# Last layer's output tail: the final two output units, the closing RMS norm, the transposes and the output scaling, reworked by token halves

A Trainium2 kernel in raw Bass, reviewed for correctness before it was run.

## The reference

~~~python
import jax, jax.numpy as jnp
from jax import lax
import numpy as np
D_MODEL = 1024
BATCH = 1
SEQ = 512
DEPTH = 2
CHUNK = 64
Q_BLOCK = 128
NORM_EPS = 1e-6
ROPE_THETA = 500000.0
A_HEADS = 8
A_KV_HEADS = 2
A_HEAD_DIM = 64
IDX_HEADS = 4
IDX_DIM = 64
TOPK_MAX = 256
ROT_DIM = A_HEAD_DIM // 4
B_HEADS = 8
B_HEAD_DIM = 64
B_LEFT_CHUNKS = 8
B_MAX_REL = 128
C_HEADS = 4
C_HEAD_DIM = 128
C_CONV = 4
A_WIDTH = A_HEADS * A_HEAD_DIM
A_KV_WIDTH = A_KV_HEADS * A_HEAD_DIM
B_WIDTH = B_HEADS * B_HEAD_DIM
C_WIDTH = C_HEADS * C_HEAD_DIM
BRANCH_WIDTH = 512
N_BRANCH = 3
IN_SPLITS = (A_WIDTH, A_KV_WIDTH, A_KV_WIDTH, IDX_HEADS * IDX_DIM, IDX_DIM, IDX_HEADS, A_WIDTH,
             B_WIDTH, B_WIDTH, B_WIDTH, B_WIDTH,
             C_WIDTH, C_WIDTH, C_WIDTH, C_HEADS, C_HEADS, C_WIDTH, C_WIDTH,
             N_BRANCH * D_MODEL)
IN_WIDTH = sum(IN_SPLITS)
kernel_name = 'hybrid_dsa_chunkattn_mlstm_block'
def rms_norm(x, g):
    xf = x.astype(jnp.float32)
    y = xf * lax.rsqrt(jnp.mean(xf * xf, axis=-1, keepdims=True) + NORM_EPS)
    return (y * g.astype(jnp.float32)).astype(x.dtype)
def rope_tables(S):
    half = ROT_DIM // 2
    inv_freq = 1.0 / (ROPE_THETA ** (jnp.arange(half, dtype=jnp.float32) * 2.0 / ROT_DIM))
    ang = jnp.arange(S, dtype=jnp.float32)[:, None] * inv_freq[None, :]
    return jnp.cos(ang), jnp.sin(ang)
def partial_rope(x, cos, sin):
    half = ROT_DIM // 2
    xf = x.astype(jnp.float32)
    x1 = xf[..., :half]
    x2 = xf[..., half:ROT_DIM]
    c = cos[:, None, :]
    s = sin[:, None, :]
    return jnp.concatenate([x1 * c - x2 * s, x2 * c + x1 * s, xf[..., ROT_DIM:]], axis=-1).astype(x.dtype)
def causal_depthwise_conv(x, w, b):
    K, C = w.shape
    y = lax.conv_general_dilated(x, w[:, None, :].astype(x.dtype), window_strides=(1,), padding=[(K - 1, 0)],
                                 dimension_numbers=('NWC', 'WIO', 'NWC'), feature_group_count=C)
    return y + b.astype(x.dtype)
def indexer_sparse_attention(q, k, v, iq, ik, iw):
    B, S = q.shape[0], q.shape[1]
    n_sel = min(TOPK_MAX, S // 4)
    nqb = S // Q_BLOCK
    G = A_HEADS // A_KV_HEADS
    scale = A_HEAD_DIM ** -0.5
    key_chunk = jnp.arange(S) // CHUNK
    iw = iw.astype(jnp.float32) * (IDX_DIM ** -0.5 * IDX_HEADS ** -0.5)
    def to_blocks(t):
        return jnp.swapaxes(t.reshape((B, nqb, Q_BLOCK) + t.shape[2:]), 0, 1)
    def one_block(args):
        qb, iqb, iwb, blk = args
        q_chunk = (blk * Q_BLOCK + jnp.arange(Q_BLOCK)) // CHUNK
        logits = jnp.einsum('bqhd,bsd->bqhs', iqb, ik, preferred_element_type=jnp.float32)
        score = jnp.einsum('bqhs,bqh->bqs', jax.nn.relu(logits), iwb)
        admissible = key_chunk[None, :] <= q_chunk[:, None]
        score = jnp.where(admissible[None], score, -jnp.inf)
        _, sel = lax.top_k(score, n_sel)
        sel_valid = key_chunk[sel] <= q_chunk[None, :, None]
        k_sel = jax.vmap(lambda kb, ib: kb[ib])(k, sel)
        v_sel = jax.vmap(lambda vb, ib: vb[ib])(v, sel)
        qg = qb.reshape(B, Q_BLOCK, A_KV_HEADS, G, A_HEAD_DIM)
        s = jnp.einsum('bqhgd,bqnhd->bhgqn', qg, k_sel, preferred_element_type=jnp.float32) * scale
        s = jnp.where(sel_valid[:, None, None], s, -jnp.inf)
        p = jax.nn.softmax(s, axis=-1).astype(v.dtype)
        o = jnp.einsum('bhgqn,bqnhd->bqhgd', p, v_sel)
        return o.reshape(B, Q_BLOCK, A_WIDTH)
    out = lax.map(one_block, (to_blocks(q), to_blocks(iq), to_blocks(iw), jnp.arange(nqb)))
    return jnp.swapaxes(out, 0, 1).reshape(B, S, A_WIDTH)
def chunked_relpos_attention(q, k, v, rel_bias):
    B, S = q.shape[0], q.shape[1]
    nc = S // CHUNK
    pad = B_LEFT_CHUNKS * CHUNK
    band = pad + CHUNK
    scale = B_HEAD_DIM ** -0.5
    kp = jnp.pad(k, ((0, 0), (pad, 0), (0, 0), (0, 0)))
    vp = jnp.pad(v, ((0, 0), (pad, 0), (0, 0), (0, 0)))
    rel = (pad + jnp.arange(CHUNK))[:, None] - jnp.arange(band)[None, :]
    bias = rel_bias.astype(jnp.float32)[:, jnp.clip(rel, -B_MAX_REL, B_MAX_REL) + B_MAX_REL]
    qc = jnp.swapaxes(q.reshape(B, nc, CHUNK, B_HEADS, B_HEAD_DIM), 0, 1)
    def one_chunk(args):
        qb, c = args
        start = c * CHUNK
        kb = lax.dynamic_slice_in_dim(kp, start, band, axis=1)
        vb = lax.dynamic_slice_in_dim(vp, start, band, axis=1)
        key_pos = start - pad + jnp.arange(band)
        s = jnp.einsum('bqhd,bkhd->bhqk', qb, kb, preferred_element_type=jnp.float32) * scale + bias[None]
        s = jnp.where((key_pos >= 0)[None, None, None, :], s, -jnp.inf)
        p = jax.nn.softmax(s, axis=-1).astype(v.dtype)
        o = jnp.einsum('bhqk,bkhd->bqhd', p, vb)
        return o.reshape(B, CHUNK, B_WIDTH)
    out = lax.map(one_chunk, (qc, jnp.arange(nc)))
    return jnp.swapaxes(out, 0, 1).reshape(B, S, B_WIDTH)
def mlstm_chunkwise(q, k, v, i_pre, f_pre, o_pre):
    B, S = q.shape[0], q.shape[1]
    nc = S // CHUNK
    H, d = C_HEADS, C_HEAD_DIM
    def chunks(t):
        t = t.astype(jnp.float32).reshape((B, nc, CHUNK) + t.shape[2:])
        return jnp.moveaxis(t, 3, 1)
    qc = chunks(q) * (d ** -0.5)
    kc = chunks(k)
    vc = chunks(v)
    ig = chunks(i_pre)
    log_f = jax.nn.log_sigmoid(chunks(f_pre))
    b = jnp.cumsum(log_f, axis=-1)
    g = b[..., -1]
    w_log = g[..., None] - b + ig
    m_loc = jnp.max(w_log, axis=-1)
    w = jnp.exp(w_log - m_loc[..., None])
    kv = jnp.einsum('bhcl,bhcld,bhcle->bhcde', w, kc, vc)
    ksum = jnp.einsum('bhcl,bhcld->bhcd', w, kc)
    def step(carry, xs):
        C, n, m = carry
        kv_c, ks_c, g_c, ml_c = xs
        m_new = jnp.maximum(g_c + m, ml_c)
        a = jnp.exp(g_c + m - m_new)
        bb = jnp.exp(ml_c - m_new)
        C_new = a[..., None, None] * C + bb[..., None, None] * kv_c
        n_new = a[..., None] * n + bb[..., None] * ks_c
        return (C_new, n_new, m_new), (C, n, m)
    init = (jnp.zeros((B, H, d, d), jnp.float32), jnp.zeros((B, H, d), jnp.float32), jnp.zeros((B, H), jnp.float32))
    xs = (jnp.moveaxis(kv, 2, 0), jnp.moveaxis(ksum, 2, 0), jnp.moveaxis(g, 2, 0), jnp.moveaxis(m_loc, 2, 0))
    _, (C_prev, n_prev, m_prev) = lax.scan(step, init, xs)
    C_prev = jnp.moveaxis(C_prev, 0, 2)
    n_prev = jnp.moveaxis(n_prev, 0, 2)
    m_prev = jnp.moveaxis(m_prev, 0, 2)
    causal = jnp.tril(jnp.ones((CHUNK, CHUNK), dtype=bool))
    D = jnp.where(causal, b[..., :, None] - b[..., None, :] + ig[..., None, :], -jnp.inf)
    m_inter = b + m_prev[..., None]
    m_row = jnp.maximum(m_inter, jnp.max(D, axis=-1))
    inter_scale = jnp.exp(m_inter - m_row)
    s_qk = jnp.einsum('bhcld,bhcsd->bhcls', qc, kc) * jnp.exp(D - m_row[..., None])
    num = jnp.einsum('bhcls,bhcse->bhcle', s_qk, vc) + inter_scale[..., None] * jnp.einsum('bhcld,bhcde->bhcle', qc, C_prev)
    den = jnp.sum(s_qk, axis=-1) + inter_scale * jnp.einsum('bhcld,bhcd->bhcl', qc, n_prev)
    h = num / jnp.maximum(jnp.abs(den), jnp.exp(-m_row))[..., None]
    h = jnp.moveaxis(h, 1, 3).reshape(B, S, H, d)
    return jax.nn.sigmoid(o_pre.astype(jnp.float32)) * h
def head_layer_norm(h, w):
    mu = jnp.mean(h, axis=-1, keepdims=True)
    hc = h - mu
    y = hc * lax.rsqrt(jnp.mean(hc * hc, axis=-1, keepdims=True) + NORM_EPS)
    return y.reshape(h.shape[0], h.shape[1], -1) * w.astype(jnp.float32)
def hybrid_layer(x, cos, sin, norm_g, w_in, b_in, f_bias, conv_w, conv_b, rel_bias, c_norm_w, w_branch, w_out):
    B, S, _ = x.shape
    h = rms_norm(x, norm_g)
    proj = jnp.einsum('bsd,de->bse', h, w_in) + b_in
    offsets = np.cumsum(IN_SPLITS)[:-1].tolist()
    (a_q, a_k, a_v, i_q, i_k, i_w, a_z, b_q, b_k, b_v, b_z,
     c_q, c_k, c_v, c_i, c_f, c_o, c_z, gates) = jnp.split(proj, offsets, axis=-1)
    a_q = partial_rope(a_q.reshape(B, S, A_HEADS, A_HEAD_DIM), cos, sin)
    a_k = partial_rope(a_k.reshape(B, S, A_KV_HEADS, A_HEAD_DIM), cos, sin)
    a_v = a_v.reshape(B, S, A_KV_HEADS, A_HEAD_DIM)
    i_q = partial_rope(i_q.reshape(B, S, IDX_HEADS, IDX_DIM), cos, sin)
    i_k = partial_rope(i_k.reshape(B, S, 1, IDX_DIM), cos, sin)[:, :, 0]
    y_a = indexer_sparse_attention(a_q, a_k, a_v, i_q, i_k, i_w)
    y_b = chunked_relpos_attention(b_q.reshape(B, S, B_HEADS, B_HEAD_DIM), b_k.reshape(B, S, B_HEADS, B_HEAD_DIM),
                                   b_v.reshape(B, S, B_HEADS, B_HEAD_DIM), rel_bias)
    qk = jax.nn.silu(causal_depthwise_conv(jnp.concatenate([c_q, c_k], axis=-1), conv_w, conv_b))
    c_q, c_k = jnp.split(qk, 2, axis=-1)
    y_c = mlstm_chunkwise(c_q.reshape(B, S, C_HEADS, C_HEAD_DIM), c_k.reshape(B, S, C_HEADS, C_HEAD_DIM),
                          c_v.reshape(B, S, C_HEADS, C_HEAD_DIM), c_i, c_f + f_bias,
                          c_o.reshape(B, S, C_HEADS, C_HEAD_DIM))
    y_c = head_layer_norm(y_c, c_norm_w).astype(x.dtype)
    branches = jnp.stack([y_a * jax.nn.silu(a_z), y_b * jax.nn.silu(b_z), y_c * jax.nn.silu(c_z)], axis=2)
    y = jnp.einsum('bsnw,nwd->bsnd', branches, w_branch)
    gate = jax.nn.sigmoid(gates.reshape(B, S, N_BRANCH, D_MODEL))
    merged = jnp.sum(gate * y, axis=2)
    return x + jnp.einsum('bsd,de->bse', merged, w_out)
def setup_inputs(seed: int = 0) -> dict:
    key = jax.random.key(seed)
    ks = jax.random.split(key, 13)
    f32 = jnp.float32
    x = jax.random.normal(ks[0], (BATCH, SEQ, D_MODEL), f32)
    norm_g = 1.0 + 0.01 * jax.random.normal(ks[1], (DEPTH, D_MODEL), f32)
    w_in = jax.random.normal(ks[2], (DEPTH, D_MODEL, IN_WIDTH), f32) * D_MODEL ** -0.5
    b_in = 0.01 * jax.random.normal(ks[3], (DEPTH, IN_WIDTH), f32)
    f_bias = jax.random.uniform(ks[4], (DEPTH, C_HEADS), f32, 3.0, 6.0)
    conv_w = jax.random.normal(ks[5], (DEPTH, C_CONV, 2 * C_WIDTH), f32) * C_CONV ** -0.5
    conv_b = 0.01 * jax.random.normal(ks[6], (DEPTH, 2 * C_WIDTH), f32)
    rel_bias = 0.1 * jax.random.normal(ks[7], (DEPTH, B_HEADS, 2 * B_MAX_REL + 1), f32)
    c_norm_w = 1.0 + 0.01 * jax.random.normal(ks[8], (DEPTH, C_WIDTH), f32)
    w_branch = jax.random.normal(ks[9], (DEPTH, N_BRANCH, BRANCH_WIDTH, D_MODEL), f32) * BRANCH_WIDTH ** -0.5
    w_out = jax.random.normal(ks[10], (DEPTH, D_MODEL, D_MODEL), f32) * D_MODEL ** -0.5
    final_g = 1.0 + 0.01 * jax.random.normal(ks[11], (D_MODEL,), f32)
    return {'x': x, 'norm_g': norm_g, 'w_in': w_in, 'b_in': b_in, 'f_bias': f_bias, 'conv_w': conv_w,
            'conv_b': conv_b, 'rel_bias': rel_bias, 'c_norm_w': c_norm_w, 'w_branch': w_branch,
            'w_out': w_out, 'final_g': final_g}
def reference(x, norm_g, w_in, b_in, f_bias, conv_w, conv_b, rel_bias, c_norm_w, w_branch, w_out, final_g):
    cos, sin = rope_tables(x.shape[1])
    for l in range(DEPTH):
        x = hybrid_layer(x, cos, sin, norm_g[l], w_in[l], b_in[l], f_bias[l], conv_w[l], conv_b[l],
                         rel_bias[l], c_norm_w[l], w_branch[l], w_out[l])
    return rms_norm(x, final_g)
_drawn_inputs = setup_inputs
def setup_inputs(seed=0):
    import zlib
    import numpy as np
    out = dict(_drawn_inputs(seed))
    spreads = {}
    factors = {'norm_g': 4.762, 'conv_b': 8.0, 'rel_bias': 8.0, 'c_norm_w': 8.0, 'final_g': 5.656}
    for name, (base, spread) in spreads.items():
        noise = np.random.default_rng([zlib.crc32(name.encode()), seed]).standard_normal(out[name].shape)
        drawn = base * np.exp(spread * noise) if base else spread * noise
        out[name] = __import__('jax').numpy.asarray(drawn.astype(out[name].dtype))
    for name, factor in factors.items():
        out[name] = (out[name] * factor).astype(out[name].dtype)
    return out
~~~

## The kernel before

This version passed the check below.

Parts that the change does not touch are left out, as marked.

~~~python
from contextlib import ExitStack
import concourse.bass as bass
from concourse import mybir
F32 = mybir.dt.float32
F32R = mybir.dt.float32r
BF16 = mybir.dt.bfloat16
ALU = mybir.AluOpType
ACT = mybir.ActivationFunctionType
P = 128
DEPTH, SEQ, D = 2, 512, 1024
NT = SEQ // P
DC = D // P
HEADS, HD = 8, 64
IDX_HEADS = 4
TOPK = 128
CH = 4
BR = 4
EPS = 1e-6
NEG = -1.0e30
INADMISSIBLE = -1.0e38
TAKEN = -3.0e38
U_IQ, U_IK, U_AK, U_AV, U_AQ = 0, 2, 3, 4, 5
U_BQ, U_BK, U_BV, U_CQ, U_CK, U_CV, U_AZ, U_BZ, U_CO, U_CZ = 9, 13, 17, 21, 25, 29, 33, 37, 41, 45
PROJ = 49
MIX = DC * 6
UNITS = PROJ + MIX + DC
LOADS = PROJ + MIX // 2 + DC
U_OUT = PROJ + MIX
PASSES = 3 * DC
XG_UNITS = 3
FREE = 1
LATE = 7 * P
WARM = 13
SLOTS = 2
RAW = 4
PIECE = 2
ROW_I, ROW_IW, ROW_F = HD, HD + 4, 96
C_GATE = PROJ
C_NORM, C_CONVB, C_CONVW, C_CNORM, C_FBIAS, PCOLS = C_GATE + 24, C_GATE + 32, C_GATE + 40, C_GATE + 72, C_GATE + 76, 128
K_ID, K_CHUNK, K_CAUSAL, K_COS, K_SIN, KCOLS, K_SEL = 0, 128, 256, 384, 896, 1408, 1408
SPREAD = 16
INDEX_AT = {U_AK + 7: 2, U_AK + 12: 3}
STACKS_A = {5: ("ak_hi",), 9: ("ak_lo", "aq_hi"), 10: ("aq_lo",)}
CUT = ("cut", None)
ROUNDS = {U_AK + n: 2 if n < 10 else 4 for n in range(4, 13)}
STACK_AT = {}
for n, step in ((2, ("aq_hi", 1)), (4, ("aq_lo", 1)), (9, ("aq_hi", 2)), (11, ("aq_lo", 2)), (17, ("aq_hi", 3)), (19, ("aq_lo", 3)),
                (25, ("bq_hi", 0)), (26, ("bk_hi", 0)), (27, ("bq_lo", 0)), (28, ("bk_lo", 0))):
    STACK_AT[n] = [step]
for h in range(1, HEADS):
    for n, kind in ((28, "bq_hi"), (29, "bk_hi"), (29, "bq_lo"), (30, "bk_lo")):
# ... lines 52 to 208 left out
SEQUENCES = [schedule(l) for l in range(DEPTH)]
SEQUENCE = SEQUENCES[-1]
# ... lines 211 to 213 left out
SCORE_USE, SCORE_USES = order("index", "scores")
SCORE_STEPS = sorted(SCORE_USE, key=SCORE_USE.get)
# ... lines 216 to 220 left out
SPARE_USE, SPARE_USES = order("turn_iw", "turn_v", "z_a", "z_b", "z_c", "turn_c", "out_gate")
SPARE_USES += 2
ITEMS = 80
GROUPS = 24
ROPE, ROPES = order("rope")
STACK_HI, STACKS = order("iq_hi", "ik_hi", "ak_hi", "aq_hi", "bq_hi", "bk_hi")
STACK_LO, _ = order("iq_lo", "ik_lo", "ak_lo", "aq_lo", "bq_lo", "bk_lo")
DVE_STEPS = 260
# ... lines 229 to 242 left out
def build(nc, x_in, x_tok_in, w_full, w_mix, params_in, rel_in, gains_in, consts_in, out, x_kept):
    ctx = ExitStack()
    with ctx:
# ... lines 246 to 258 left out
        ROW = SEQ * 4
# ... lines 260 to 306 left out
        MASK_AT = {1: 0, 2: 256, 3: 640}
# ... lines 308 to 311 left out
        SUM_AT = [0, 512, 896, 1152]
        TILE_AT = [0, 128, 384, 768]
        BLOCKS = [(TILE_AT[t] + s * P, SUM_AT[s] + (t - s) * P) for t in range(NT) for s in range(t + 1)]
# ... lines 315 to 353 left out
        def psum(name):
            return ctx.enter_context(nc.psum_tensor(name, [P, SEQ], F32))
# ... lines 356 to 360 left out
        def sem(name):
            return ctx.enter_context(nc.semaphore(name))
# ... lines 363 to 371 left out
        tok_ready, spread_ready = sem("tok_ready"), sem("spread_ready")
        spare_full, spare_free = sem("spare_full"), sem("spare_free")
        evac, roped, conv_sum, conv_tanh, conv_done = (
            sem("evac"), sem("roped"), sem("conv_sum"), sem("conv_tanh"), sem("conv_done"))
        small_ready, score_part = sem("small_ready"), sem("score_part")
        score_full, score_free = sem("score_full"), [sem("score_free0"), sem("score_free1")]
        max_ready, prob_ready = sem("max_ready"), sem("prob_ready")
        turn_full, turn_free = sem("turn_full"), [sem("turn_free0"), sem("turn_free1")]
        out_full, out_free = sem("out_full"), sem("out_free")
        z_ready, gated_ready, y_hi_ready, y_ready = sem("z_ready"), sem("gated_ready"), sem("y_hi_ready"), sem("y_ready")
        neg_abs, log_ready, rows_ready, rows_hi = sem("neg_abs"), sem("log_ready"), sem("rows_ready"), sem("rows_hi")
        decay_ready, floor_ready, ones_col = sem("decay_ready"), sem("floor_ready"), sem("ones_col")
        og_used, var_ready, dev_ready, normed = sem("og_used"), sem("var_ready"), sem("dev_ready"), sem("normed")
        gate_ready, mix_f, mix_hi, mix_ready = sem("gate_ready"), sem("mix_f"), sem("mix_hi"), sem("mix_ready")
        x_step, xg_hi_done, xg_ready = sem("x_step"), sem("xg_hi_done"), sem("xg_ready")
        x_tok_s = [sem(f"x_tok_loaded{t}") for t in range(NT)]
        sums_ready = sem("sums_ready")
        sums_done = sem("sums_done")
        gain_ready, turned_full, turned_free = sem("gain_ready"), sem("turned_full"), sem("turned_free")
        post_x = [sem("post_x0"), sem("post_x1")]
        chain, chain_mix, chain_out = sem("chain"), sem("chain_mix"), sem("chain_out")
        x_kept_s, x_back_s = sem("x_kept"), sem("x_back")
        stack_hi, stack_ready = sem("stack_hi"), sem("stack_ready")
        h_full = [pad[:, 0, 3:3 + SEQ], pad[:, 1, 3:3 + SEQ], gated[:, :], z_tanh[:, :]]
        held = {"pe": sem("pe_held"), "dve": sem("dve_held"), "pool": sem("pool_held")}
        def hold(eng, name):
            eng.sem_inc(held[name], 1)
        block = ctx.enter_context(nc.Block())
        @block.sync
        def _(sp):
            def load_x(c):
                sp.dma_start(xT[:, c:c + 2, :], x_in[c * P:(c + 2) * P, :].rearrange("(c p) n -> p c n", p=P)).then_inc(x_in_s[c // 2], 16)
            def load(l, u, b, source, nk):
                raw = raw_of(l, b)
                sp.wait_ge(split_full, l * UNITS + u + 1)
                sp.dma_start(w_raw[:, raw, 0:nk, :], source).then_inc(raw_full[raw], 16)
            def full(n):
                return w_full[bass.ds(n, 1), :, :].rearrange("a p (k c) -> (a p) k c", c=P)
            for l in range(DEPTH):
                def load_params():
                    sp.wait_ge(par_done, l * 3 + FREE)
                    sp.dma_start(par_next[:], params_in[bass.ds(l, 1), :, :].rearrange("a p c -> (a p) c")).then_inc(params_in_s, 16)
                def load_tokens(t):
                    sp.dma_start(stage[:, t, :], x_tok_in[t * P:(t + 1) * P, :]).then_inc(x_tok_s[t], 16)
                if l == 0:
                    sp.dma_start(gains[:], gains_in).then_inc(consts_in_s[2], 16)
                    load_x(0)
                    load(l, 0, 0, full(0), DC)
# ... lines 420 to 424 left out
                    load_tokens(2)
                    sp.dma_start(ident, consts_in[:, K_ID:K_ID + P]).then_inc(consts_in_s[0], 16)
                    load_tokens(3)
                    load_params()
# ... lines 429 to 434 left out
                for u in range(RAW if l == 0 else 0, PROJ):
                    load(l, u, u, full(l * LOADS + u), DC)
                    if u == RAW + 1 and l > 0:
                        sp.wait_ge(x_step, l * DC + DC)
                        sp.dma_start(x_kept, xT[:, :, :].rearrange("p c n -> p (c n)")).then_inc(x_kept_s, 16)
                    if u == U_CZ:
                        sp.wait_ge(score_full, l * SCORE_USES + SCORE_USE[("scores", 63)] + 1)
                        if l == 0:
                            sp.dma_start(xT[:, :, :], x_in.rearrange("(c p) n -> p c n", p=P)).then_inc(x_back_s, 16)
                        else:
                            sp.dma_start(xT[:, :, :].rearrange("p c n -> p (c n)"), x_kept).then_inc(x_back_s, 16)
                with sp.Fori(0, DC // 2) as i:
                    for b in range(12):
# ... lines 448 to 456 left out
            for t in range(NT):
                for half in range(2):
                    sp.wait_ge(post_x[half], t + 1)
                sp.dma_start(out[t * P:(t + 1) * P, :], turned[:, t, :]).then_inc(out_s, 16)
            sp.wait_ge(out_s, 16 * NT)
        @block.gpsimd
        def _(pool):
            pool.sem_inc(split_full, RAW)
            pool.sem_inc(acc_full, SLOTS)
            pool.memset(ones[:], 1.0).then_inc(ones_ready, 1)
            pool.memset(pad[:], 0.0).then_inc(ones_ready, 1)
            pool.memset(decay_r[:].bitcast(F32), 0.0).then_inc(ones_ready, 1)
            for free in (*acc_free, spare_free, *score_free, *turn_free, out_free, mix_f, mix_ready, par_done):
                pool.sem_inc(free, FREE)
            def split(l, u, b, nk):
                slot, raw = slot_of(l, b), raw_of(l, b)
                pool.wait_ge(w_hi_done, l * UNITS + u + 1)
                for k in range(0, nk, PIECE):
                    part = slice(k, k + PIECE)
                    last = pool.tensor_tensor(w_lo[:, slot, part, :], w_raw[:, raw, part, :], w_hi[:, slot, part, :].bitcast(F32),
                                              ALU.subtract)
                last.then_inc(split_full, 1)
            for l in range(DEPTH):
                for u in range(3):
# ... lines 481 to 498 left out
        def _(pe):
# ... lines 500 to 502 left out
            pe.wait_ge(ones_ready, 3)
            def product(l, u, b, more, hi, lo, nk, first=0, to=PASSES, per_chunk=None):
                slot, uses = slot_of(l, b), more + (l * UNITS + b) // SLOTS
                if first == 0:
                    pe.wait_ge(w_hi_done, l * UNITS + u + 1)
                    pe.wait_ge(acc_free[slot], uses + FREE)
                for i in range(first, min(to, 3 * nk)):
                    if i == 2 * nk:
                        pe.wait_ge(split_full, l * UNITS + u + (RAW + 1))
                    k = i // 2 if i < 2 * nk else i - 2 * nk
                    if per_chunk and i < 2 * nk and i % 2 == 0:
                        per_chunk(k)
                    w, x = (w_lo, hi) if i >= 2 * nk else (w_hi, lo if i % 2 else hi)
                    last = pe.matmul(acc[slot][:, :], w[:, slot, k, :], x[:, k, :], start=(i == 0), stop=(i == 3 * nk - 1))
                if to == PASSES:
                    last.then_inc(acc_full, 1)
            def use_spare(l, step):
                pe.wait_ge(spare_free, l * SPARE_USES + SPARE_USE[step] + 2 + FREE)
            def norm_sum(n):
                if n == 0:
                    pe.sem_inc(spare_full, 1)
                    return
                pe.wait_ge(spare_free, n * SPARE_USES + FREE)
                pe.wait_ge(sq_ready, n)
                for t in range(NT):
                    last = pe.matmul(spare[:, t:t + 1], norm[:, t * P:(t + 1) * P], ones[:, 0:1], start=True, stop=True)
                last.then_inc(spare_full, 1)
            def norm_spread(n):
                pe.wait_ge(spread_ready, n + 1)
                pe.matmul(spare[:, :], ones[:, 0:P], turn[:, :], start=True, stop=True).then_inc(spare_full, 1)
            def turn_x(c):
                pe.wait_ge(gain_ready, c + 1)
                if c >= 4:
                    pe.wait_ge(turned_free, c - 3)
                for t in range(NT):
                    last = pe.transpose((ps_s + ps_t)[c % 4][:, t * P:(t + 1) * P], x_gain[:, c, t * P:(t + 1) * P], ident)
                last.then_inc(turned_full, 1)
            def scores_bank(l, step):
                use = SCORE_USE[step]
                was, of = (use - 2, l) if use >= 2 else (use - 2 + SCORE_USES, l - 1)
                if of >= 0 and by_mask(SCORE_STEPS[was]):
                    pe.wait_ge(max_ready, of * 64 + SCORE_STEPS[was][1] + 1)
                elif of >= 0:
                    pe.wait_ge(score_free[use % 2], freed(of, was) + FREE)
                return ps_s[use % 2]
            for l in range(DEPTH):
                for kind, n in SEQUENCES[l]:
                    step = (kind, n)
                    if kind == "passes":
                        n, first, to = n
                        product(l, n, n, 0, h_hi if n >= XG_UNITS else xg_hi, h_lo if n >= XG_UNITS else xg_lo, DC, first, to,
                                (lambda k: pe.wait_ge(xg_ready, l * DC + k + 1)) if n == 0 else
                                (lambda k: pe.wait_ge((h_even, h_odd)[k % 2], l * (DC // 2) + k // 2 + 1)) if n == XG_UNITS else None)
                    elif kind == "norm_sum":
                        norm_sum(l)
# ... lines 558 to 582 left out
                    elif kind == "scores":
# ... lines 584 to 598 left out
                        else:
# ... lines 600 to 604 left out
                            pe.matmul(bank[:, t * P:w], sel_r[:, h * P:(h + 1) * P], decay_r[:, o + t * P:o + w], start=True, stop=False)
                            pe.matmul(bank[:, t * P:w], ident_b[:, :], causal_b[:, :], start=False, stop=True).then_inc(score_full, 1)
                            pe.wait_ge(turn_free[n % 2], l * (ITEMS // 2) + n // 2 + FREE)
                            pe.wait_ge(conv_done, l * 2 * CH + 2 * CH)
                            for s in range(t + 1):
# ... lines 610 to 612 left out
                    elif kind == "turn_p":
                        branch, h, t = item(n)
                        if branch != "c":
                            pe.wait_ge(turn_free[n % 2], l * (ITEMS // 2) + n // 2 + FREE)
                            pe.wait_ge(prob_ready, l * ITEMS + n + 1)
                            for s in range(t + 1):
                                last = pe.transpose(ps_t[n % 2][:, s * P:(s + 1) * P], prob[:, n % 3, s * P:(s + 1) * P], ident)
                            last.then_inc(turn_full, 1)
                    elif kind == "values":
                        branch, h, t = item(n)
                        pe.wait_ge(turn_free[n % 2], l * (ITEMS // 2) + n // 2 + 1 + FREE)
                        g, place, size = group(n)
                        if place == 0:
                            pe.wait_ge(out_free, l * GROUPS + g + FREE)
                        if branch != "c":
                            pe.wait_ge(spare_free, l * SPARE_USES + SPARE_USE[("turn_v", U_AV if branch == "a" else U_CQ - 1)] + 3 + FREE)
                            v, f = (av, h // BR * HD) if branch == "a" else (bv, h * HD)
                            for s in range(t + 1):
                                last = pe.matmul(ps_o[:, place * HD:(place + 1) * HD], prob_t[:, n % 2, s * P:(s + 1) * P],
                                                 v[:, s, f:f + HD], start=(s == 0), stop=(s == t))
                        else:
                            pe.wait_ge(spare_free, l * SPARE_USES + SPARE_USE[("turn_v", U_AZ - 1)] + 3 + FREE)
                            pe.wait_ge(ones_col, l + 1)
                            for s in range(t + 1):
# ... lines 637 to 639 left out
                    elif kind in ("z_a", "z_b", "z_c"):
# ... lines 641 to 643 left out
                        else:
                            pe.wait_ge(out_free, l * GROUPS + (8 if kind == "z_a" else 16) + FREE)
                        for t in range(NT):
                            last = pe.transpose(spare[:, t * P:(t + 1) * P], att[kind[2]][:, t, n * P:(n + 1) * P], ident)
# ... lines 648 to 654 left out
                            last = pe.transpose(spare[:, (NT + t) * CH:(NT + t + 1) * CH], run_max[:, t * P:(t + 1) * P],
                                                ident[0:CH, 0:CH])
                        last.then_inc(spare_full, 1)
                    elif kind == "out_gate":
                        use_spare(l, step)
                        pe.wait_ge(evac, evacs(l, U_CO + n))
                        for t in range(NT):
                            last = pe.transpose(spare[:, t * P:(t + 1) * P], (z_tanh, z)[n % 2][:, t * P:(t + 1) * P], ident)
                        last.then_inc(spare_full, 1)
                with pe.Fori(0, DC) as j:
                    for b in range(3):
                        product(l, j * 6 + (PROJ + b), PROJ + b, j * 3, h_hi, h_lo, DC)
                    for b, (hi, lo) in enumerate(((ya_hi, ya_lo), (yb_hi, yb_lo), (yc_hi, yc_lo))):
                        pe.wait_ge(y_ready, l * 12 + 4 * b + 4)
                        product(l, j * 6 + (PROJ + 3 + b), PROJ + 3 + b, j * 3, hi, lo, BR)
                product(l, U_OUT, U_OUT, 0, merged_hi, merged_lo, DC, per_chunk=
                        lambda k: pe.wait_ge(mix_ready, l * DC + (k + 1 + FREE)))
                product(l, U_OUT + 1, U_OUT + 1, 0, merged_hi, merged_lo, DC)
                for c in range(2, DC):
                    product(l, U_OUT + c, U_OUT + c, 0, merged_hi, merged_lo, DC)
                    if l == DEPTH - 1:
                        turn_x(c - 2)
            turn_x(DC - 2)
            norm_sum(DEPTH)
            turn_x(DC - 1)
        @block.scalar
        def _(act):
            def keep_turned(c):
                act.wait_ge(turned_full, c + 1)
                act.activation(turned[:, :, c * P:(c + 1) * P], (ps_s + ps_t)[c % 4][:, :].rearrange("p (t q) -> p t q", t=NT), ACT.Copy)\
                   .then_inc(turned_free, 1)
            def high_part(l, first, uses, b, nk=DC):
                raw, slot = raw_of(l, b), slot_of(l, b)
                act.wait_ge(raw_full[raw], (uses + ((l * UNITS + b) // RAW + 1)) * 16)
                act.wait_ge(acc_full, l * UNITS + first + (b + 1))
                act.activation(w_hi[:, slot, 0:nk, :], w_raw[:, raw, 0:nk, :], ACT.Copy).then_inc(w_hi_done, 1)
            act.wait_ge(ones_ready, 1)
            act.activation(tok[:, 0:1], ones[:, 0:1], ACT.Sqrt)
            act.wait_ge(consts_in_s[2], 16)
            for c in range(DC):
                if c % 2 == 0:
                    act.wait_ge(x_in_s[c // 2], 16)
                act.activation(xg_hi[:, c, :], xT[:, c, :], ACT.Copy, scale=gains[:, c:c + 1]).then_inc(xg_hi_done, 1)
                if c == 1:
                    high_part(0, 0, 0, 0)
            high_part(0, 0, 0, 1)
            for l in range(DEPTH):
                if l > 0:
                    high_part(l, 0, 0, 0)
                    act.wait_ge(x_step, l * DC + DC)
                    act.activation(xg_hi[:, DC - 1, :], xT[:, DC - 1, :], ACT.Copy, scale=gains[:, bass.ds(l * DC + (DC - 1), 1)])\
                       .then_inc(xg_hi_done, 1)
# ... lines 707 to 709 left out
                def read_sums(n):
                    act.wait_ge(acc_full, l * UNITS + n + (SLOTS + 1))
                    src, free = acc[slot_of(l, n)][:, :], acc_free[slot_of(l, n)]
                    bias, half = par[:, n:n + 1], par_half[:, n:n + 1]
# ... lines 714 to 726 left out
                    if U_CO <= n < U_CZ:
                        act.wait_ge(gated_ready, l * 12 + 8)
                        if n >= U_CO + 2:
                            act.wait_ge(og_used, l * CH + n - U_CO - 1)
                        act.activation((z_tanh, z)[(n - U_CO) % 2][:, :], src, ACT.Tanh, bias=half, scale=0.5).then_inc(evac, 1)
                        act.wait_ge(evac, evacs(l, n))
                        act.sem_inc(free, 1)
                        return
                    scale = 1.0
                    if n < XG_UNITS:
                        act.activation(iq[:, n, :] if n < U_IK else ik[:, :], src, ACT.Copy).then_inc(evac, 1)
                        act.wait_ge(evac, evacs(l, n))
                        act.sem_inc(free, 1)
# ... lines 740 to 748 left out
                    else:
# ... lines 750 to 755 left out
                        elif n - 2 >= U_BV:
                            act.wait_ge(spare_full, l * SPARE_USES + SPARE_USE[("turn_v", n - 2)] + 3)
                    act.activation(dst, src, ACT.Identity, bias=bias, scale=scale).then_inc(evac, 1)
                    act.wait_ge(evac, evacs(l, n))
                    act.sem_inc(free, 1)
                for kind, n in SEQUENCES[l]:
# ... lines 762 to 769 left out
                    elif kind == "norm_sum":
                        act.wait_ge(mean_ready, l + 1)
                        act.activation(tok[:, :], tok[:, :], ACT.Sqrt).then_inc(std_ready, 1)
                        act.wait_ge(params_in_s, l * 16 + 16)
# ... lines 774 to 842 left out
                    elif kind == "conv_gate":
                        act.wait_ge(conv_sum, l * 8 + n + 1)
                        act.activation(z_tanh[:, :], turn[:, :], ACT.Tanh, scale=0.5).then_inc(conv_tanh, 1)
                    elif kind == "index":
                        t, h = n
# ... lines 848 to 858 left out
                    elif kind == "exp":
# ... lines 860 to 865 left out
                        else:
# ... lines 867 to 870 left out
                            else:
                                act.wait_ge(turn_free[(n - 3) % 2], l * (ITEMS // 2) + (n - 3) // 2 + 1 + FREE)
                            if n == 64:
                                act.wait_ge(spare_free, l * SPARE_USES + SPARE_USE[("turn_c", 0)] + 3 + FREE)
                            for s in range(t + 1):
                                last = act.activation(prob[:, n % 3, s * P:(s + 1) * P], ps_s[use % 2][:, s * P:(s + 1) * P],
# ... lines 877 to 888 left out
                    elif kind == "y_split":
                        act.wait_ge(gated_ready, l * 12 + n + 1)
                        act.activation((ya_hi, yb_hi, yc_hi)[n // BR][:, n % BR, :], gated[:, :], ACT.Copy).then_inc(y_hi_ready, 1)
                    elif step == ("rows", 0):
                        act.wait_ge(neg_abs, l + 1)
                        act.activation(log1p, log1p, ACT.Exp).then_inc(log_ready, 1)
                        act.wait_ge(log_ready, l * 2 + 1)
                        act.activation(log1p, log1p, ACT.Ln, bias=ones[0:CH, 0:1]).then_inc(log_ready, 1)
                    elif kind == "row_parts":
                        act.wait_ge(rows_ready, l + 1)
                        for to, at_ in BLOCKS:
                            last = act.activation(decay_r[0:CH, to:to + P], decay[:, at_:at_ + P], ACT.Copy)
                        last.then_inc(rows_hi, 1)
                        act.activation(run_max[:, :], run_max[:, :], ACT.Exp, scale=-1.0).then_inc(floor_ready, 1)
                    elif kind == "deviation":
                        act.wait_ge(var_ready, l + 1)
                        act.activation(dev[:, :, :], dev[:, :, :], ACT.Sqrt).then_inc(dev_ready, 1)
                act.wait_ge(y_ready, l * 12 + 12)
                with act.Fori(0, DC // 2) as i:
                    for j in range(2):
                        for b in range(3):
                            act.wait_ge(acc_full, l * UNITS + i * 12 + (PROJ + 6 * j + b + SLOTS + 1))
                            if b == 0:
                                act.wait_ge(mix_f, l * DC + i * 2 + (j + FREE))
                            act.activation(prob[:, b, :], acc[slot_of(l, PROJ + b)][:, :], ACT.Tanh,
                                           bias=par_half[:, bass.ds(i * 2 + (C_GATE + DC * b + j), 1)], scale=0.5).then_inc(gate_ready, 1)
                            act.wait_ge(gate_ready, l * 24 + i * 6 + (3 * j + b + 1))
                            act.sem_inc(acc_free[slot_of(l, PROJ + b)], 1)
                            high_part(l, i * 12, i * 3, PROJ + 6 * j + b + 2, DC if b == 0 else BR)
                        high_part(l, i * 12, i * 3, PROJ + 6 * j + 5, BR)
                        high_part(l, i * 12, i * 3, PROJ + 6 * j + 6)
                        act.wait_ge(mix_f, l * DC + i * 2 + (j + 1 + FREE))
                        act.activation(merged_hi[:, bass.ds(i * 2 + j, 1), :], gated[:, :].rearrange("p (a n) -> p a n", a=1), ACT.Copy,
                                       scale=0.5).then_inc(mix_hi, 1)
                        high_part(l, i * 12, i * 3, PROJ + 6 * j + 7)
                act.activation(tok[:, 0:1], ones[:, 0:1], ACT.Sqrt)
                for c in range(DC):
                    if c + 2 < DC:
                        high_part(l, 0, 0, U_OUT + 2 + c)
                    if l == DEPTH - 1:
                        if c >= 3:
                            keep_turned(c - 3)
                        act.wait_ge(x_step, l * DC + (DC + c + 1))
                        act.activation(x_gain[:, c, :], xT[:, c, :], ACT.Copy, scale=gains[:, DEPTH * DC + c:DEPTH * DC + c + 1])\
                           .then_inc(gain_ready, 1)
                        continue
                    if c == DC - 1:
                        break
                    act.wait_ge(x_step, l * DC + (DC + c + 1))
                    act.activation(xg_hi[:, c, :], xT[:, c, :], ACT.Copy, scale=gains[:, bass.ds(l * DC + (DC + c), 1)])\
                       .then_inc(xg_hi_done, 1)
            for c in range(DC - 3, DC - 1):
                keep_turned(c)
            act.wait_ge(mean_ready, DEPTH + 1)
            act.activation(tok[:, :], tok[:, :], ACT.Sqrt).then_inc(std_ready, 1)
            act.wait_ge(tok_ready, DEPTH + 1)
            act.wait_ge(turned_free, DC - 1)
            act.wait_ge(turned_full, DC)
            for t in range(NT):
                act.activation(turned[:, t, D - P:D], ps_t[1][:, t * P:(t + 1) * P], ACT.Copy, scale=tok[:, t:t + 1]).then_inc(post_x[1], 1)
        @block.vector
        def _(dve):
            count = [0]
            def link(ins):
                count[0] += 1
                ins.then_inc(chain, 1)
                dve.wait_ge(chain, base[0] + count[0])
            base = [0]
            dve.wait_ge(ones_ready, 3)
            dve.wait_ge(consts_in_s[2], 16)
            for c in range(DC):
                if c % 2 == 0:
                    dve.wait_ge(x_in_s[c // 2], 16)
                dve.wait_ge(xg_hi_done, c + 1)
                dve.scalar_tensor_tensor(xg_lo[:, c, :], xT[:, c, :], gains[:, c:c + 1], xg_hi[:, c, :].bitcast(F32),
                                         ALU.mult, ALU.subtract).then_inc(xg_ready, 1)
            dve.sem_inc(x_step, DC)
            PRE = 0
            def norm_mean(n):
                if n == 0:
                    for t in (2, 3):
# ... lines 970 to 972 left out
                        dve.tensor_tensor_reduce(out=score[:, :, :].rearrange("p a n -> p (a n)"), in0=stage[:, t, :], in1=stage[:, t, :], scale=1.0, scalar=0.0,
                                                 op0=ALU.mult, op1=ALU.add, accum_out=row_sum[:, t:t + 1]).then_inc(sums_done, 1)
                    dve.wait_ge(sums_done, 2)
                    dve.wait_ge(sums_ready, 2)
# ... lines 977 to 979 left out
                dve.tensor_scalar(tok[:, :], spare[:, 0:NT] if n else row_sum[:, 0:NT], 1.0 / D, EPS, ALU.mult, ALU.add)\
                   .then_inc(mean_ready, 1)
            def norm_factor(n):
                dve.wait_ge(std_ready, n + 1)
                dve.reciprocal(tok[:, :], tok[:, :]).then_inc(tok_ready, 1)
                dve.wait_ge(tok_ready, n + 1)
            def norms(n):
                norm_mean(n)
                norm_factor(n)
                dve.tensor_tensor(turn[:, :].rearrange("p (t q) -> p t q", t=NT), ident.unsqueeze(1).broadcast_to([P, NT, P]),
                                  tok[:, :].unsqueeze(2).broadcast_to([P, NT, P]), ALU.mult).then_inc(spread_ready, 1)
                dve.sem_inc(spare_free, 1)
                dve.wait_ge(spare_full, n * SPARE_USES + 2)
            for l in range(DEPTH):
# ... lines 994 to 1002 left out
                for kind, n in SEQUENCES[l]:
                    step = (kind, n)
                    if kind == "norm_sum":
                        norms(l)
                        dve.wait_ge(par_done, l * 3 + 1 + FREE)
                    elif kind == "h":
                        if n >= 4:
# ... lines 1010 to 1219 left out
                    elif kind == "deviation":
                        dve.tensor_scalar(dev[:, :, :], moments[:, :, :, 1], 4.0 * EPS, None, ALU.add).then_inc(var_ready, 1)
                        dve.wait_ge(dev_ready, l + 1)
                        link(dve.reciprocal(dev[:, :, :], dev[:, :, :]))
# ... lines 1224 to 1230 left out
                with dve.Fori(0, DC) as j:
                    for b in range(3):
                        dve.wait_ge(acc_full, l * UNITS + j * 6 + (PROJ + 3 + b + SLOTS + 1))
                        dve.wait_ge(gate_ready, l * 24 + j * 3 + (b + 1))
                        if b == 0:
                            dve.wait_ge(mix_ready, l * DC + j + FREE)
                        dve.scalar_tensor_tensor((gated, z, z)[b][:, :], prob[:, b, :], 1.0, acc[slot_of(l, PROJ + 3 + b)][:, :], ALU.add, ALU.mult)\
                           .then_inc(chain_mix, 1)
                        dve.wait_ge(chain_mix, l * (4 * DC) + j * 4 + ((1, 2, 4)[b]))
                        dve.sem_inc(acc_free[slot_of(l, PROJ + 3 + b)], 1)
                        if b == 1:
                            dve.tensor_tensor(gated[:, :], gated[:, :], z[:, :], ALU.add).then_inc(chain_mix, 1)
                            dve.wait_ge(chain_mix, l * (4 * DC) + j * 4 + 3)
                    dve.tensor_tensor(gated[:, :], gated[:, :], z[:, :], ALU.add).then_inc(mix_f, 1)
                    dve.wait_ge(mix_hi, l * DC + j + 1)
                    dve.scalar_tensor_tensor(merged_lo[:, bass.ds(j, 1), :], gated[:, :].rearrange("p (a n) -> p a n", a=1), 0.5,
                                             merged_hi[:, bass.ds(j, 1), :].bitcast(F32), ALU.mult, ALU.subtract).then_inc(mix_ready, 1)
                dve.memset(norm[:, :], 0.0).then_inc(chain_out, 1)
                dve.wait_ge(chain_out, l * (2 * DC + 1) + 1)
                hold(dve, "dve")
                dve.wait_ge(x_back_s, 16 * (l + 1))
                def x_update(c, chunk, b):
                    slot = slot_of(l, U_OUT + b)
                    xc, part = xT[:, chunk, :], "p (a n) -> p a n"
                    dve.wait_ge(acc_full, l * UNITS + c + (U_OUT + SLOTS + 1))
                    dve.tensor_tensor(xc, xc, acc[slot][:, :].rearrange(part, a=1), ALU.add).then_inc(x_step, 1)
                    dve.wait_ge(x_step, l * DC + c + (DC + 1))
                    dve.sem_inc(acc_free[slot], 1)
                    dve.tensor_tensor(turn[:, :].rearrange(part, a=1), xc, xc, ALU.mult).then_inc(chain_out, 1)
                    dve.wait_ge(chain_out, l * (2 * DC + 1) + c * 2 + 2)
                    dve.tensor_tensor(norm[:, :], norm[:, :], turn[:, :], ALU.add).then_inc(chain_out, 1)
                    dve.wait_ge(chain_out, l * (2 * DC + 1) + c * 2 + 3)
                def xg_low(c, chunk, gain):
                    dve.wait_ge(xg_hi_done, l * DC + c + (DC + 1))
                    dve.scalar_tensor_tensor(xg_lo[:, chunk, :], xT[:, chunk, :], gain, xg_hi[:, chunk, :].bitcast(F32),
                                             ALU.mult, ALU.subtract).then_inc(xg_ready, 1)
                for c in range(DC):
                    x_update(c, slice(c, c + 1), c % 2)
                    if l < DEPTH - 1 and c < DC - 1:
                        xg_low(c, slice(c, c + 1), gains[:, l * DC + DC + c:l * DC + DC + c + 1])
                dve.sem_inc(sq_ready, 1)
            norm_mean(DEPTH)
            norm_factor(DEPTH)
            dve.wait_ge(turned_free, LATE // P)
            for t in range(NT):
                dve.tensor_scalar(turned[:, t, 0:LATE], turned[:, t, 0:LATE], tok[:, t:t + 1], None, ALU.mult).then_inc(post_x[0], 1)
def kernel(**inputs):
    import numpy as np
    import concourse.bacc as bacc
    from concourse.bass_utils import run_bass_kernel_spmd
    a = {k: np.ascontiguousarray(v) for k, v in inputs.items()}
    f32 = a["x"].dtype
    w, b = a["w_in"], a["b_in"]
    half = np.arange(HD)
    def cols(start):
        return np.arange(start, start + P)
    offs = {"aq": 0, "ak": 512, "av": 640, "iq": 768, "ik": 1024, "iw": 1088, "az": 1092, "bq": 1604, "bk": 2116, "bv": 2628,
            "bz": 3140, "cq": 3652, "ck": 4164, "cv": 4676, "ci": 5188, "cf": 5192, "co": 5196, "cz": 5708, "gates": 6220}
    keys = np.full(P, -1)
    keys[0:HD] = offs["ik"] + half
    for at_, name in ((ROW_I, "ci"), (ROW_IW, "iw"), (ROW_F, "cf")):
        keys[at_:at_ + 4] = offs[name] + np.arange(4)
    units = [cols(offs["iq"]), cols(offs["iq"] + P), keys, cols(offs["ak"]), cols(offs["av"])]
    units += [np.concatenate([offs["aq"] + j * HD + half, offs["aq"] + (j + 4) * HD + half]) for j in range(4)]
# ... lines 1295 to 1336 left out
    args = [nc.dram_tensor(k, v.shape, mybir.dt.from_np(v.dtype), kind="ExternalInput").ap() for k, v in arrays.items()]
    out = nc.dram_tensor("out", (SEQ, D), F32, kind="ExternalOutput").ap()
    x_kept = nc.dram_tensor("x_kept", (P, DC * SEQ), F32, kind="Internal").ap()
# ... lines 1340 to 1343 left out
~~~

## The change

In the last layer, output units 6 and 7 are now computed as two 256-token halves instead of whole 512-token units. The sum of squares, token factor, transposes, scaling and output DMAs of tokens 0–255 can then run while TensorE is still computing tokens 256–511. Weights stay in their two slots for both halves, and the existing counters `acc_full`, `x_step`, `gain_ready` and `turned_full` continue as n = 2*half + c, which runs 6 to 9. Six new semaphores carry the two-step norm, and the second half's sums go to `ps_o` instead of `spare`.

~~~diff
--- before.py
+++ after.py
@@ -29,8 +29,10 @@
 PASSES = 3 * DC
 XG_UNITS = 3
 FREE = 1
 LATE = 7 * P
+HALF = SEQ // 2
+WHOLE = DC - 2
 WARM = 13
 SLOTS = 2
 RAW = 4
 PIECE = 2
@@ -386,8 +388,10 @@
         x_step, xg_hi_done, xg_ready = sem("x_step"), sem("xg_hi_done"), sem("xg_ready")
         x_tok_s = [sem(f"x_tok_loaded{t}") for t in range(NT)]
         sums_ready = sem("sums_ready")
         sums_done = sem("sums_done")
+        last_squares, last_sums, last_mean, last_std, last_tok, last_chain = [sem(n) for n in
+            ("last_squares", "last_sums", "last_mean", "last_std", "last_tok", "last_chain")]
         gain_ready, turned_full, turned_free = sem("gain_ready"), sem("turned_full"), sem("turned_free")
         post_x = [sem("post_x0"), sem("post_x1")]
         chain, chain_mix, chain_out = sem("chain"), sem("chain_mix"), sem("chain_out")
         x_kept_s, x_back_s = sem("x_kept"), sem("x_back")
@@ -529,8 +533,34 @@
                 last.then_inc(spare_full, 1)
             def norm_spread(n):
                 pe.wait_ge(spread_ready, n + 1)
                 pe.matmul(spare[:, :], ones[:, 0:P], turn[:, :], start=True, stop=True).then_inc(spare_full, 1)
+            def half_product(half, c, first, to):
+                u = DEPTH * UNITS - DC + c
+                slot, cols = u % SLOTS, slice(half * HALF, (half + 1) * HALF)
+                if first == 0:
+                    pe.wait_ge(w_hi_done, u + 1)
+                    pe.wait_ge(acc_free[slot], u // SLOTS + half + FREE)
+                for i in range(first, to):
+                    if i == 2 * DC:
+                        pe.wait_ge(split_full, u + RAW + 1)
+                    k = i // 2 if i < 2 * DC else i - 2 * DC
+                    w, x = (w_lo, merged_hi) if i >= 2 * DC else (w_hi, merged_lo if i % 2 else merged_hi)
+                    last = pe.matmul(acc[slot][:, cols], w[:, slot, k, :], x[:, k, cols], start=(i == 0), stop=(i == PASSES - 1))
+                if to == PASSES:
+                    last.then_inc(acc_full, 1)
+            def half_sums(half):
+                pe.wait_ge(last_squares, half + 1)
+                for t in (2 * half, 2 * half + 1):
+                    last = pe.matmul((spare, ps_o)[half][:, t:t + 1], norm[:, t * P:(t + 1) * P], ones[:, 0:1], start=True, stop=True)
+                last.then_inc(last_sums, 1)
+            def half_turn(half, c):
+                n = 2 * half + c
+                pe.wait_ge(gain_ready, n + 1)
+                pe.wait_ge(turned_free, n - 3)
+                for t in (2 * half, 2 * half + 1):
+                    last = pe.transpose((ps_s + ps_t)[n % 4][:, t * P:(t + 1) * P], x_gain[:, c, t * P:(t + 1) * P], ident)
+                last.then_inc(turned_full, 1)
             def turn_x(c):
                 pe.wait_ge(gain_ready, c + 1)
                 if c >= 4:
                     pe.wait_ge(turned_free, c - 3)
@@ -669,15 +699,26 @@
                         product(l, j * 6 + (PROJ + 3 + b), PROJ + 3 + b, j * 3, hi, lo, BR)
                 product(l, U_OUT, U_OUT, 0, merged_hi, merged_lo, DC, per_chunk=
                         lambda k: pe.wait_ge(mix_ready, l * DC + (k + 1 + FREE)))
                 product(l, U_OUT + 1, U_OUT + 1, 0, merged_hi, merged_lo, DC)
-                for c in range(2, DC):
+                for c in range(2, DC if l < DEPTH - 1 else WHOLE):
                     product(l, U_OUT + c, U_OUT + c, 0, merged_hi, merged_lo, DC)
                     if l == DEPTH - 1:
                         turn_x(c - 2)
-            turn_x(DC - 2)
-            norm_sum(DEPTH)
-            turn_x(DC - 1)
+            half_product(0, WHOLE, 0, PASSES)
+            turn_x(WHOLE - 2)
+            half_product(0, WHOLE + 1, 0, PASSES)
+            turn_x(WHOLE - 1)
+            half_product(1, WHOLE, 0, 2 * DC)
+            half_turn(0, WHOLE)
+            half_product(1, WHOLE, 2 * DC, PASSES)
+            half_sums(0)
+            half_turn(0, WHOLE + 1)
+            half_product(1, WHOLE + 1, 0, 2 * DC)
+            half_turn(1, WHOLE)
+            half_product(1, WHOLE + 1, 2 * DC, PASSES)
+            half_sums(1)
+            half_turn(1, WHOLE + 1)
         @block.scalar
         def _(act):
             def keep_turned(c):
                 act.wait_ge(turned_full, c + 1)
@@ -927,8 +968,10 @@
                         high_part(l, 0, 0, U_OUT + 2 + c)
                     if l == DEPTH - 1:
                         if c >= 3:
                             keep_turned(c - 3)
+                        if c == WHOLE:
+                            break
                         act.wait_ge(x_step, l * DC + (DC + c + 1))
                         act.activation(x_gain[:, c, :], xT[:, c, :], ACT.Copy, scale=gains[:, DEPTH * DC + c:DEPTH * DC + c + 1])\
                            .then_inc(gain_ready, 1)
                         continue
@@ -936,17 +979,37 @@
                         break
                     act.wait_ge(x_step, l * DC + (DC + c + 1))
                     act.activation(xg_hi[:, c, :], xT[:, c, :], ACT.Copy, scale=gains[:, bass.ds(l * DC + (DC + c), 1)])\
                        .then_inc(xg_hi_done, 1)
-            for c in range(DC - 3, DC - 1):
-                keep_turned(c)
-            act.wait_ge(mean_ready, DEPTH + 1)
-            act.activation(tok[:, :], tok[:, :], ACT.Sqrt).then_inc(std_ready, 1)
-            act.wait_ge(tok_ready, DEPTH + 1)
-            act.wait_ge(turned_free, DC - 1)
-            act.wait_ge(turned_full, DC)
-            for t in range(NT):
-                act.activation(turned[:, t, D - P:D], ps_t[1][:, t * P:(t + 1) * P], ACT.Copy, scale=tok[:, t:t + 1]).then_inc(post_x[1], 1)
+            def half_gain(half, c):
+                cols = slice(half * HALF, (half + 1) * HALF)
+                act.wait_ge(x_step, DEPTH * DC + 2 * half + c + 1)
+                act.activation(x_gain[:, c, cols], xT[:, c, cols], ACT.Copy, scale=gains[:, DEPTH * DC + c:DEPTH * DC + c + 1])\
+                   .then_inc(gain_ready, 1)
+            def keep_half(half, c):
+                n, tiles = 2 * half + c, slice(2 * half, 2 * half + 2)
+                act.wait_ge(turned_full, n + 1)
+                act.activation(turned[:, tiles, c * P:(c + 1) * P],
+                               (ps_s + ps_t)[n % 4][:, half * HALF:(half + 1) * HALF].rearrange("p (t q) -> p t q", t=2), ACT.Copy)\
+                   .then_inc(turned_free, 1)
+            for half in range(2):
+                half_gain(half, WHOLE)
+                if half == 0:
+                    keep_turned(WHOLE - 2)
+                    half_gain(half, WHOLE + 1)
+                    keep_turned(WHOLE - 1)
+                    keep_half(half, WHOLE)
+                else:
+                    keep_half(half, WHOLE)
+                    half_gain(half, WHOLE + 1)
+                act.wait_ge(last_mean, half + 1)
+                act.activation(tok[:, 2 * half:2 * half + 2], tok[:, 2 * half:2 * half + 2], ACT.Sqrt).then_inc(last_std, 1)
+                act.wait_ge(last_tok, half + 1)
+                n = 2 * half + WHOLE + 1
+                act.wait_ge(turned_full, n + 1)
+                for t in (2 * half, 2 * half + 1):
+                    act.activation(turned[:, t, D - P:D], (ps_s + ps_t)[n % 4][:, t * P:(t + 1) * P], ACT.Copy, scale=tok[:, t:t + 1])\
+                       .then_inc(post_x[1], 1)
         @block.vector
         def _(dve):
             count = [0]
             def link(ins):
@@ -1263,18 +1326,44 @@
                 def xg_low(c, chunk, gain):
                     dve.wait_ge(xg_hi_done, l * DC + c + (DC + 1))
                     dve.scalar_tensor_tensor(xg_lo[:, chunk, :], xT[:, chunk, :], gain, xg_hi[:, chunk, :].bitcast(F32),
                                              ALU.mult, ALU.subtract).then_inc(xg_ready, 1)
-                for c in range(DC):
+                for c in range(DC if l < DEPTH - 1 else WHOLE):
                     x_update(c, slice(c, c + 1), c % 2)
                     if l < DEPTH - 1 and c < DC - 1:
                         xg_low(c, slice(c, c + 1), gains[:, l * DC + DC + c:l * DC + DC + c + 1])
-                dve.sem_inc(sq_ready, 1)
-            norm_mean(DEPTH)
-            norm_factor(DEPTH)
-            dve.wait_ge(turned_free, LATE // P)
-            for t in range(NT):
-                dve.tensor_scalar(turned[:, t, 0:LATE], turned[:, t, 0:LATE], tok[:, t:t + 1], None, ALU.mult).then_inc(post_x[0], 1)
+                if l < DEPTH - 1:
+                    dve.sem_inc(sq_ready, 1)
+            def half_update(half, c):
+                n, cols = 2 * half + c, slice(half * HALF, (half + 1) * HALF)
+                x, u = xT[:, c, cols], DEPTH * UNITS - DC + c
+                dve.wait_ge(acc_full, DEPTH * UNITS - DC + n + SLOTS + 1)
+                dve.tensor_tensor(x, x, acc[u % SLOTS][:, cols], ALU.add).then_inc(x_step, 1)
+                dve.wait_ge(x_step, DEPTH * DC + n + 1)
+                dve.sem_inc(acc_free[u % SLOTS], 1)
+                dve.tensor_tensor(turn[:, cols], x, x, ALU.mult).then_inc(last_chain, 1)
+                dve.wait_ge(last_chain, 2 * (n - WHOLE) + 1)
+                add = dve.tensor_tensor(norm[:, cols], norm[:, cols], turn[:, cols], ALU.add)
+                if c == WHOLE:
+                    add.then_inc(last_chain, 1)
+                    dve.wait_ge(last_chain, 2 * (n - WHOLE) + 2)
+                else:
+                    add.then_inc(last_squares, 1)
+                    dve.sem_inc(last_chain, 1)
+            def half_factor(half):
+                both = tok[:, 2 * half:2 * half + 2]
+                dve.wait_ge(last_sums, half + 1)
+                dve.tensor_scalar(both, (spare, ps_o)[half][:, 2 * half:2 * half + 2], 1.0 / D, EPS, ALU.mult, ALU.add).then_inc(last_mean, 1)
+                dve.wait_ge(last_std, half + 1)
+                dve.reciprocal(both, both).then_inc(last_tok, 1)
+                dve.wait_ge(last_tok, half + 1)
+            for half in range(2):
+                half_update(half, WHOLE)
+                half_update(half, WHOLE + 1)
+                half_factor(half)
+                dve.wait_ge(turned_free, LATE // P + half)
+                for t in (2 * half, 2 * half + 1):
+                    dve.tensor_scalar(turned[:, t, 0:LATE], turned[:, t, 0:LATE], tok[:, t:t + 1], None, ALU.mult).then_inc(post_x[0], 1)
 def kernel(**inputs):
     import numpy as np
     import concourse.bacc as bacc
     from concourse.bass_utils import run_bass_kernel_spmd
~~~

## The check

The check is the build for the chip, then a run in the instruction-level simulator with its race detector on. The run must end, and the outputs must be finite and agree with the reference within bounds. The ways it can end:

A. it passes
B. a data race: two accesses to the same memory (SBUF, PSUM or DRAM) that nothing orders, a PSUM bank conflict among them
C. a semaphore race: a wait that different increments can meet, or an increment or clear that is not ordered with a wait and can change what the wait sees
D. deadlock or hang: instructions wait on each other for ever, whether the build finds the cycle, the simulator stops, or the run times out
E. NaN or inf turns up in an output or on the way
F. wrong values: finite, but they differ from the reference by more than the check allows
G. a read of memory that was never written or still holds another tile's data, or an access out of bounds
H. the build refuses the kernel: no space, an operand or instruction that the hardware rules do not allow, or a check of the builder such as low-precision accumulation
I. the chip stops the program with an error

## The review, before the run

Constants: UNITS = 105, DC = 8, WHOLE = 6, HALF = 256. The last two units are global 208 (slot 0) and 209 (slot 1).

**Accumulator banks (highest risk).** Both halves of a unit share one PSUM bank, and the second half's `start=True` touches the bank that DVE reads for the first.
- `pe.wait_ge(acc_free[slot], u // SLOTS + half + FREE)` asks 105 for half 0 and 106 for half 1, in both slots. Each slot has 104 earlier uses plus FREE, so 105 is exactly the release by `x_update(4)` or `x_update(5)`.
- 106 needs `dve.sem_inc(acc_free[u % SLOTS], 1)` in `half_update(0, c)`, which follows the wait on `x_step`. DVE's read is therefore finished.
- By the Trainium skill's PSUM page, a first matmul clears accumulate bits over its own bank only. The transposes placed between passes 16 and 17 go to other banks and leave the open group intact.

**`acc_full`.** Unit 207 leaves 210. The half products give 211 to 214, and `half_update` asks 205 + n with n = 6..9. The partial call with `to = 16` does not increment. No later unit overwrites `w_hi` or `w_lo`.

**`x_step`.** It is 16 after layer 0 and 22 after six whole updates, then 23 to 26. `half_update` and `half_gain` both ask 17 + n.

**Transpose banks.**
- n = 6, 7, 8, 9 use banks 2, 3, 0, 1. `turned_free >= n - 3` asks 3, 4, 5, 6, which are the keeps of chunks 2, 3, 4, 5, the previous tenants.
- ScalarE keeps 0–3 before the `break` at c == WHOLE, then 4 and 5, then the two halves of chunk 6, for a total of 8. DVE's `LATE // P + half` asks 7, then 8.
- `gain_ready` and `turned_full` both run to 10 in the order PE consumes or produces them.

**Norm sums.**
- `half_sums` drops the old `spare_free` wait. The last earlier readers of `spare` and `ps_o` belong to the branches. They precede the mix loop, and DVE's `last_squares` comes after it.
- Reads and writes agree: `spare[:, 0:2]` and `ps_o[:, 2:4]`. Each half waits for both chunk-7 and chunk-6 squares.
- `last_chain` runs 1, 2, 3, 4 for half 0 and 5 to 8 for half 1, matching 2*(n-6)+1 and +2. The `sem_inc` replacing the chunk-7 add cannot satisfy a wait early, because the next wait also needs the next multiply.

**`tok`.** Disjoint column pairs go mean on DVE, Sqrt on ScalarE, reciprocal on DVE, with a wait at each step. ScalarE's earlier dummy Sqrt into `tok[:, 0:1]` precedes its `gain_ready` increments, which PE awaits before `half_sums(0)`.

**`turned` and output.** DVE scales columns 0:896 of tiles 0–1, ScalarE writes 896:1024 of them, and `keep_half(1, 6)` writes tiles 2–3. These are disjoint. `post_x` still counts t = 0..3 in order on both engines, so the sync loop needs no change.

**Deadlock walk.**
- `half_turn(0, 6)` needs `half_update(0, 6)` and `half_gain(0, 6)`.
- `half_turn(1, 6)` waits for ScalarE to finish half 0. That needs `last_tok` 1 and `turned_full` 8, both enabled by PE work issued earlier.
- DVE's `half_update(1, 6)` needs product (1, 6), which ends before `half_sums(0)`.
- `half_sums(1)` needs product (1, 7), also already issued. No cycle found.

**Shapes and numerics.** The `t=2` rearrange gives [128, 2, 128] on both sides. The passes and their order per column are the same as before, so values should match the previous version.

**Removed counters.** `sq_ready` is still raised for layer 0 and consumed by `norm_sum(1)`. No shown code waits for the DEPTH-th norm through the old semaphores.

Least trust: the unguarded reuse of `spare` and `ps_o` in `half_sums`. Its ordering is only transitive, through DVE's later progress, and their last readers are in lines not shown. The first four `turn_x` calls reuse `ps_s` and `ps_t` in the same way and passed. Hidden aliasing of `x_gain` is a smaller doubt.

Chances: A 0.90, B 0.04, C 0.02, D 0.015, E 0.003, F 0.01, G 0.004, H 0.007, I 0.001.

Forecast: A.

## The result

The version passed the check. It also gave the right result on a Trainium2 chip.

## Which parts matter

Each of these was run through the same check:

- the change without its part at lines 940 to 948 (from `for c in range(DC - 3, DC - 1):`) of the kernel before: deadlocked ("DeadlockException: Deadlock detected! / simulate(): machine quiescent with 9 timeline(s) still parked — deadlock: /   core 0 I-12508: parked on SemWait { wait: SyncWait { sync_type: semaphore, id: 181, ant_name: Some("last_sums"), wait_mode: sem_ge_imm, wait_value: Some(1), wait_reg: None }, receive_overhead_ns: 7 }")
- the change without its part at lines 1267 to 1276 (from `for c in range(DC):`) of the kernel before: deadlocked ("DeadlockException: Deadlock detected! / simulate(): machine quiescent with 16 timeline(s) still parked — deadlock: /   core 0 I-12524: parked on SemWait { wait: SyncWait { sync_type: semaphore, id: 133, ant_name: Some("spare_full"), wait_mode: sem_ge_imm, wait_value: Some(59), wait_reg: None }, receive_overhead_ns: 7 }")

## Why

The pass and the right result on a chip decide that the version holds. The reasons below come from the code; the slips are not run.

**Accumulator banks.** A unit's two halves share one PSUM bank. The first half waits for `acc_free` 105, the release by whole update 4 or 5. The second half waits for 106 through `pe.wait_ge(acc_free[slot], u // SLOTS + half + FREE)`. Only `dve.sem_inc(acc_free[u % SLOTS], 1)` in `half_update(0, c)` brings 106, and it stands after the wait on `x_step` that shows the read has ended. Without `+ half` the wait would already be met, and TensorE could write the bank while VectorE reads it. The Trainium skill's PSUM page calls that a collision, different columns included.

**Counters carried on.** With n = 2*half + c running 6, 7, 8, 9, `acc_full` goes 211 to 214, `x_step` 23 to 26, and `gain_ready` and `turned_full` 7 to 10. Each has one producing engine for these steps, and producer and consumer use the same order.

**Transpose banks.** n = 6..9 take banks 2, 3, 0, 1. `pe.wait_ge(turned_free, n - 3)` asks for 3 to 6, which are the copies of chunks 2 to 5, the former tenants. ScalarE makes those copies in chunk order, so each count names its tenant.

**Norm.** `last_chain` orders each square and add. The last add of a half raises `last_squares`, which `half_sums` awaits. TensorE then reads half 0 of `norm`. VectorE writes half 1, in separate columns, after its wait for `last_sums` 1 in `half_factor(0)`, so those reads have ended by then. The chain through `last_sums`, `last_mean`, `last_std` and `last_tok` passes the two columns of `tok` between engines.

**Order on each queue.** On TensorE, `half_sums(0)` and `half_turn(0, WHOLE + 1)` stand before `half_turn(1, WHOLE)`. The last needs `gain_ready` 9, which ScalarE raises only after its waits for `last_mean` 1 and `turned_full` 8. Had `half_sums(0)` come after `half_turn(1, WHOLE)`, the three engines would wait in a ring.

**Runs with a part left out.**
- Old ScalarE tail: VectorE completes both half-0 updates and reaches `half_factor(0)`, which waits for `last_sums` 1, the printed wait. TensorE raises it in `half_sums(0)`, but earlier in its own code stands `half_turn(0, WHOLE)`, waiting for `gain_ready` 7. The loop with the new `break` gives 6, and `half_gain`, the only source of the seventh, is gone.
- Old VectorE tail: VectorE goes on to `norm_mean(DEPTH)`. The printed wait is `spare_full` 59, most likely the one there. Its raise was `norm_sum(DEPTH)` on TensorE, which the change removed. TensorE in turn cannot pass `half_sums(0)`, because nothing raises `last_squares`.

Both runs show that the engines' tails belong together. They do not test any single count.

**Not settled.** Some lines of `norm_mean`, any wait on `spare_full` among them, and the value of `SPARE_USES` are left out, so placing the value 59 is an inference. The last earlier readers of `spare` and `ps_o`, and the storage behind `x_gain`, are also in lines left out; the clean race check is the evidence for them. TensorE's part was not left out in any run, and no time was printed.

## On a chip

The version also gave the right result on a Trainium2 chip, so for values the simulator's pass was borne out there. Whether the split shortens the tail is left open, since no timing is shown.

## The review in hindsight

The forecast was right. The deciding steps were the counts: `acc_free` 105 against 106 for the two halves of one bank, and `turned_free` 3 to 6 matched with the former tenant of each transpose bank. The deadlock walk also held: it placed `half_sums(0)` and `half_turn(0, 7)` ahead of `half_turn(1, 6)` in TensorE's order, which is what keeps ScalarE's half-0 waits from closing a ring.

The place given the least trust, the reuse of `spare` and `ps_o` without a direct wait, raised no race. The review could only argue it through VectorE's later progress, since the last readers stand in lines left out, and it said so. No real flaw shows.

## What to carry to other kernels

When a unit of work is split into halves that share a PSUM bank, check that the second half waits for the release of the first, one count higher, and not again for the release of the earlier tenant. When a tail is rewritten on several engines, list every semaphore whose raise or wait moved, and find the partner of each on the other engines. Both runs that kept one engine's old tail ended in a deadlock. Then read each queue in code order and see that whatever the other engines need to go on stands before the wait for them.
